# A change to a kernel

A Trainium2 kernel in raw Bass. Each change is traced through the code before it is run; then its result is given, and at the end why.

## The inputs

From the reference program:

~~~python
D_MODEL = 1024
BATCH = 1
SEQ = 256
DEPTH = 2
PLE_DIM = 256
D_FF = 2816
LN_EPS = 1e-5
DEEPNORM_ALPHA = (2 * DEPTH) ** 0.25
DEEPNORM_BETA = (8 * DEPTH) ** -0.25
MACARON_W = 0.5
RW_HEADS = 8
RW_HEAD = 64
RW_WIDTH = RW_HEADS * RW_HEAD
RW_DECAY_LORA = 64
RW_AAA_LORA = 64
RW_GATE_LORA = 160
RW_GN_EPS = 1e-5 * RW_HEAD
GLA_HEADS = 4
GLA_DK = 64
GLA_DV = 128
GLA_GATE_LORA = 16
GLA_GATE_NORM = 16.0
GLA_CHUNK = 64
GDN_HEADS = 4
GDN_DK = 128
GDN_DV = 128
GDN_CONV = 4
GDN_CHUNK = 64
HEAD_NORM_EPS = 1e-6
L2_EPS = 1e-6
N_BRANCH = 3
BRANCH_WIDTH = 512
RW_SPLITS = (RW_WIDTH, RW_WIDTH, RW_WIDTH, RW_DECAY_LORA, RW_AAA_LORA, RW_GATE_LORA)
GLA_SPLITS = (GLA_HEADS * GLA_DK, GLA_HEADS * GLA_DK, GLA_HEADS * GLA_DV, GLA_GATE_LORA, GLA_HEADS * GLA_DV)
GDN_QKV = GDN_HEADS * (2 * GDN_DK + GDN_DV)
GDN_SPLITS = (GDN_QKV, GDN_HEADS, GDN_HEADS, GDN_HEADS * GDN_DV)
RW_IN = sum(RW_SPLITS)
D_IN = sum(GROUP_SPLITS)
GRID_W = 64
CTX_LEN = 256
N_MIXERS = 2
def setup_inputs(seed=0):
    out = dict(first_inputs(seed))
    for name, value in second_inputs(seed + 1).items():
        if name != "x":
            out[name + "_2"] = value
    return out
def setup_inputs(seed=0):
    import zlib
    import numpy as np
    out = dict(_drawn_inputs(seed))
    spreads = {}
    factors = {'rw_w2': 8.0,
     'rw_a0': 8.0,
     'rw_a2': 3.638,
     'rw_k_k': 8.0,
     'rw_k_a': 8.0,
     'rw_r_k': 3.361,
     'rw_gn_g': 8.0,
     'rw_gn_b': 8.0,
     'gla_gk_w2': 8.0,
     'gla_norm_g': 8.0,
     'gdn_a_log': 3.57,
     'gdn_norm_g': 8.0,
     'ctx_2': 2.802,
     'norm_mix_w_2': 3.761,
     'attn_q_norm_2': 8.0,
     'attn_k_norm_2': 8.0,
     'hgrn_out_norm_2': 6.819,
     'norm_ffn_w_2': 3.311}
    for name, (base, spread) in spreads.items():
        noise = np.random.default_rng([zlib.crc32(name.encode()), seed]).standard_normal(out[name].shape)
        drawn = base * np.exp(spread * noise) if base else spread * noise
        out[name] = jnp.asarray(drawn.astype(out[name].dtype))
    for name, factor in factors.items():
        out[name] = (out[name] * factor).astype(out[name].dtype)
    return out
~~~

## The kernel

This version passes the check below. Parts that the changes do not touch are left out, as marked.

~~~python
from contextlib import ExitStack
import numpy as np
import concourse.bass as bass
from concourse import mybir
F32 = mybir.dt.float32
U32 = mybir.dt.uint32
ACT = mybir.ActivationFunctionType
ALU = mybir.AluOpType
AX = mybir.AxisListType
P = 128
D = 1024
KT = D // P
SEQ = 256
CTX = 256
DEPTH = 2
# ... lines 16 to 19 left out
C = 64
LEVELS = [1, 2, 4, 8, 16, 32]
RING = 3
# ... lines 23 to 31 left out
        self.wait_ge, self.sem_inc = eng.wait_ge, eng.sem_inc
    def up(self, sem, n=1):
        self.raised[sem.name] = self.raised.get(sem.name, 0) + n
        return n
    def sent(self, sem):
        return self.raised[sem.name]
    def due(self, sem, n=1):
        self.seen[sem.name] = self.seen.get(sem.name, 0) + n
        return self.seen[sem.name]
class Banks:
    def __init__(self, banks, filled, freed):
        self.banks, self.filled, self.freed = banks, filled, freed
        self.opened = self.taken = 0
    def next_free(self):
        return self.opened + 1
    def free_bank(self):
        self.opened += 1
        return self.banks[(self.opened - 1) % len(self.banks)]
    def next_filled(self):
        return self.taken + 1
    def filled_bank(self):
        self.taken += 1
        return self.banks[(self.taken - 1) % len(self.banks)]
def constants():
# ... lines 56 to 62 left out
    def pair(h, right, left):
# ... lines 64 to 67 left out
    tok = np.arange(SEQ)
# ... lines 69 to 73 left out
    at, cols, n = {}, [], 0
    for name, m in parts.items():
        at[name] = (n, m.shape[1])
# ... lines 77 to 82 left out
def two_blocks(nc, a, out):
    ctx = ExitStack()
    with ctx:
# ... lines 86 to 130 left out
        dve_bank_filled = sem("dve_bank_filled")
        dve_bank_freed = sem("dve_bank_freed")
        dve_step = sem("dve_step")
# ... lines 134 to 144 left out
        own_values_ready = sem("own_values_ready")
# ... lines 146 to 174 left out
        mix_rows_landed = sem("mix_rows_landed")
# ... lines 176 to 203 left out
        rwkv_T_ready = sem("rwkv_T_ready")
        sa_ready = sem("sa_ready")
# ... lines 206 to 212 left out
        state_ready = sem("state_ready")
        std_ready = sem("std_ready")
        sw_ready = sem("sw_ready")
        v_tok_ready = sem("v_tok_ready")
# ... lines 217 to 220 left out
        x_rows_ready = sem("x_rows_ready")
# ... lines 222 to 241 left out
        bank_all = ctx.enter_context(nc.psum_tensor("bank", [P, 8, 512], F32))
        psum = [bank_all[:, i] for i in range(8)]
        to_dve = Banks(psum[:4], dve_bank_filled, dve_bank_freed)
# ... lines 245 to 247 left out
        ctok = sb("ctok", [P, 2, D])
# ... lines 249 to 254 left out
        ident, ones, half_ones, head_sel = const("ident"), const("ones"), const("half_ones"), const("head_sel")
        identc, pick = const("identc"), const("pick")
        inclU, strictU, causal2, resets = const("inclU"), const("strictU"), const("causal2"), const("resets")
        lvlT = const("lvlT").rearrange("p (l i) -> p l i", l=len(LEVELS))
        lvl = const("lvl").rearrange("p (l i) -> p l i", l=len(LEVELS))
        rows = sb("rows", [P, P])
# ... lines 261 to 263 left out
        gnp = sb("gnp", [P, 2, 512])
# ... lines 265 to 273 left out
        arena = sb("arena", [P, arena_cols])
        def at(off, *shape):
            n = int(np.prod(shape))
            assert off + n <= arena_cols, (off, shape, arena_cols)
            v = arena[:, off:off + n]
            if len(shape) == 2:
                v = v.rearrange("p (a b) -> p a b", a=shape[0])
            if len(shape) == 3:
                v = v.rearrange("p (a b c) -> p a b c", a=shape[0], b=shape[1])
            if len(shape) == 4:
                v = v.rearrange("p (a b c d) -> p a b c d", a=shape[0], b=shape[1], c=shape[2])
            return v
# ... lines 286 to 294 left out
        def sp_program(eng):
            sp = Side(eng)
            blocks = [0]
            def load(*parts):
                n = blocks[0]
                eng.wait_ge(block_used, sp.due(block_used))
                for k0, c0, src in parts:
                    kk, w = src.shape[1], src.shape[2]
                    if k0 is None:
                        dst = ring[:, n % RING].rearrange("p k n -> p (k n)")[:, 0:kk * w].rearrange(
                            "p (k n) -> p k n", n=w)
                    else:
                        dst = ring[:, n % RING, k0:k0 + kk, c0:c0 + w]
                    eng.dma_start(dst, src).then_inc(block_landed[n % RING], 16)
# ... lines 309 to 366 left out
        class Tensor(Side):
# ... lines 368 to 372 left out
            def mm(self, o, lhsT, rhs, start=True, stop=True):
                return self.e.matmul(o, lhsT, rhs, start=start, stop=stop, skip_group_check=True)
            def turn(self, o, x, n=P):
                return self.e.transpose(o, x, ident[0:n, 0:n])
# ... lines 377 to 491 left out
        def pe_ffn7(pe, between, in_down=None):
# ... lines 493 to 499 left out
            for b in range(11):
                between(b)
                n = 11 * f + b
                chain, single, pair = psum[b % 2], psum[2], psum[3]
# ... lines 504 to 576 left out
        def act_ffn7(act, between, in_down=None, between_streams=None):
# ... lines 578 to 585 left out
            for b in range(11):
                between(b)
                n = 11 * f + b
                chain, pair = psum[b % 2], psum[3]
# ... lines 590 to 601 left out
            for half in range(2 * w.streams):
# ... lines 603 to 610 left out
                e.copy(w.kept[:, 0], banks[0][:, 0:256]).then_inc(down_kept, act.up(down_kept))
                act.wait_ge(down_kept, act.sent(down_kept))
                act.wait_ge(down_products, 7 * h + 4)
                e.copy(w.kept[:, 1], banks[3][:, 0:256]).then_inc(down_kept, act.up(down_kept))
# ... lines 615 to 641 left out
        def dve_ffn7(dve, apply, early_rows=None, in_down=None):
# ... lines 643 to 660 left out
            for b in range(11):
                n = 11 * f + b
                single, pair = psum[2], psum[3]
# ... lines 664 to 690 left out
            last = 2 * w.streams - 1
# ... lines 692 to 834 left out
        def act_ln_turn(act, l, n, tt, qs, between=None):
# ... lines 836 to 916 left out
        brT = held(4, SEQ)
        br_tok = held(2, 512)
# ... lines 919 to 921 left out
        g2a = lnp[:, 0, 512:1024]
        g2b = lnp[0:32, 1, 0:512]
# ... lines 924 to 930 left out
        def pool_mix(pool, l):
# ... lines 932 to 934 left out
            e.memset(rows[:], 0.0).then_inc(pool_step, pool.up(pool_step))
            pool.wait_ge(pool_step, pool.sent(pool_step))
            def row(r, v):
                n = v.shape[0] // P
                e.dma_start(rows[r:r + n, :], v.rearrange("(r p) -> r p", p=P)).then_inc(rows_landed, 16)
            row(MU, a["rw_mu"][l, 0:1792])
            e.dma_start(rows[MU + 14:MU + 15, 0:32], a["rw_mu"][l, 1792:1824].rearrange("(a n) -> a n", a=1)
# ... lines 942 to 947 left out
            row(GKB, a["gla_gk_b"][l])
# ... lines 949 to 955 stand in the diff
                e.dma_start(ab_par[:, j], a[n][l:l + 1, :].broadcast_to([P, 4])).then_inc(mix_rows_landed, 16)
# ... lines 957 to 959 left out
            e.dma_start(g2a, a["rw_g2"][l, 0:128, :]).then_inc(lora_landed, 16)
            e.dma_start(g2b, a["rw_g2"][l, 128:160, :]).then_inc(lora_landed, 16)
# ... lines 962 to 964 left out
        r_T = w(4, SEQ)
        vT = w(4, SEQ)
        loT = w(3, SEQ)
        sw = w(4, SEQ)
        eLx = w(4, SEQ)
        eiL = w(4, SEQ)
        sq = w(4, SEQ)
        PREP_END = w.o
# ... lines 973 to 979 stand in the diff
        bonus = small[:, 40:56]
        m = Bump(WORK)
        M4 = m(8, 4, C)
        Am = m(8, C)
        Pm = m(8, C)
        BKtok = m(2, 512)
        gn_tmp = m(512)
        Hst = m(4, 64)
# ... lines 988 to 998 stand in the diff
            pe.wait_ge(to_dve.freed, to_dve.next_free())
            bank = to_dve.free_bank()
            mm = pe.turn(bank[:, 0:P], rows[:])
# ... lines 1002 to 1012 left out
            for rows_ in (slice(0, 64), slice(64, 128)):
                for pair in range(2):
                    pe.wait_ge(to_act.freed, to_act.next_free())
                    bank = to_act.free_bank()
                    for j in range(2):
                        hp = 2 * pair + j
                        mm = pe.mm(bank[:, j * SEQ:(j + 1) * SEQ], lora_w[rows_, hp * P:(hp + 1) * P], loT[rows_, 0])
                        if j:
                            mm.then_inc(to_act.filled, 1)
# ... lines 1022 to 1029 stand in the diff
            pe.used()
            pe.wait_ge(sq_ready, pe.due(sq_ready))
            for g in range(2):
                pe.wait_ge(to_dve.freed, to_dve.next_free())
                bank = to_dve.free_bank()
                mm = pe.mm(bank[:], half_ones, sq[:, 2 * g:2 * g + 2])
# ... lines 1036 to 1044 left out
            for tt in range(2):
                mm = pe.e.transpose(bank[:, 24 * tt:24 * tt + 24], gla_lo[NARROW, tt * P:(tt + 1) * P], ident[NARROW, NARROW])
# ... lines 1047 to 1054 left out
            for hp in range(2):
                mm = pe.mm(bank[:, hp * SEQ:(hp + 1) * SEQ], gk2[:, hp * P:(hp + 1) * P], gla_lo[32:48, :])
# ... lines 1057 to 1063 stand in the diff
            pe_branch(pe, lambda: pe_turn_merged(pe, 0))
            pe_merged(pe)
# ... lines 1066 to 1076 left out
        def act_gate(act, half, tt, first=None, last=None):
            if half == tt == 0 if first is None else first:
# ... lines 1079 to 1086 left out
            if half == tt == 1 if last is None else last:
                act.sem_inc(gates_ready, act.up(gates_ready))
# ... lines 1089 to 1101 stand in the diff
                pe_tok(pe, wide4, to_dve, half * 512, 512, lambda k, t: brT[:, k, t * P:(t + 1) * P], (tt,), K=4)
            turn(0)
            blk = pe.block()
            wide4 = blk.rearrange("p k n -> p (k n)").rearrange("p (k n) -> p k n", n=D)
            pe.wait_ge(brT_ready, pe.due(brT_ready))
            product(0, 0)
            if not turn_last:
                turn(1)
            product(0, 1)
            if turn_last:
                turn(1)
            pe.wait_ge(brT_ready, pe.due(brT_ready))
            product(1, 0)
            if between:
                between()
            product(1, 1)
            pe.used()
# ... lines 1119 to 1182 left out
        def dve_mix(dve, l):
# ... lines 1184 to 1187 left out
            dve.wait_ge(to_dve.freed, dve.sent(to_dve.freed))
            dve.sem_inc(cols_free, dve.up(cols_free))
# ... lines 1190 to 1196 stand in the diff
        def act_mix(act, l):
            act_rwkv_inputs(act)
# ... lines 1199 to 1207 left out
            act.e.activation(sq[:], sq[:], ACT.Sqrt).then_inc(norm_ready, act.up(norm_ready))
            act.wait_ge(norm_ready, act.sent(norm_ready))
            for tt in range(2):
                act.wait_ge(to_act.filled, to_act.next_filled())
                bank = to_act.filled_bank()
                act.e.copy(gla_v[:, tt], bank[:]).then_inc(to_act.freed, act.up(to_act.freed))
# ... lines 1214 to 1220 left out
            act.wait_ge(to_act.filled, to_act.next_filled())
            bank = to_act.filled_bank()
# ... lines 1223 to 1234 stand in the diff
                ins = act.e.copy(gdn_T[:, 2 * g:2 * g + 2], bank[:].rearrange("p (a b) -> p a b", a=2))
                ins.then_inc(to_act.freed, act.up(to_act.freed))
# ... lines 1237 to 1245 left out
        def act_rwkv_inputs(act):
            act.wait_ge(cols_ready, act.due(cols_ready))
            act.wait_ge(lora_mixed, act.due(lora_mixed))
            act.e.activation(loT[0:64, 0], loT[0:64, 0], ACT.Tanh).then_inc(act_step, act.up(act_step))
            act.wait_ge(act_step, act.sent(act_step))
            act.e.activation(loT[:, 1], loT[:, 1], ACT.Sigmoid).then_inc(act_step, act.up(act_step))
            act.wait_ge(act_step, act.sent(act_step))
            act.e.activation(loT[0:32, 2], loT[0:32, 2], ACT.Sigmoid).then_inc(lora_in_ready, act.up(lora_in_ready))
            act.wait_ge(lora_in_ready, act.sent(lora_in_ready))
            for dst, col, ready in ((sw, W0, sw_ready), (bT, A0, a_ready)):
# ... lines 1256 to 1268 left out
                act.sem_inc(ready, act.up(ready))
            for tt in range(2):
                act.wait_ge(to_act.filled, to_act.next_filled())
                bank = to_act.filled_bank()
                act.e.copy(g_tok[:, tt], bank[:]).then_inc(to_act.freed, act.up(to_act.freed))
                act.wait_ge(to_act.freed, act.sent(to_act.freed))
            act.sem_inc(g_ready, act.up(g_ready))
        def act_rwkv_exps(act):
            act.wait_ge(L_ready, act.due(L_ready))
            act.e.activation(eiL[:], eL[:], ACT.Exp, scale=RWK_C).then_inc(act_step, act.up(act_step))
            act.wait_ge(act_step, act.sent(act_step))
            act.e.activation(eL[:], eL[:], ACT.Exp, scale=-RWK_C).then_inc(act_step, act.up(act_step))
            act.wait_ge(act_step, act.sent(act_step))
# ... lines 1282 to 1293 stand in the diff
                if tt == 0:
                    act_gate(act, 1, 1, False, False)
        def act_clear(act, x, c):
            other = CHUNKS[1 - c]
            ins = act.e.activation(x[other].rearrange("p (a n) -> p a n", n=P),
# ... lines 1299 to 1309 stand in the diff
            ins.then_inc(head_std_ready, act.up(head_std_ready))
# ... lines 1311 to 1319 stand in the diff
            groups = [tiles[0:2], tiles[2:3]] + [tiles[i:i + 2] for i in range(3, 15, 2)]
            for gi, group in enumerate(groups):
# ... lines 1322 to 1353 left out
            v.tensor_tensor(eLx[:], eL[:], sw[:], ALU.subtract).then_inc(L_ready, dve.up(L_ready))
# ... lines 1355 to 1359 left out
            v.tensor_tensor(sq[:], sw[:], sw[:], ALU.mult).then_inc(sq_ready, dve.up(sq_ready))
# ... lines 1361 to 1369 left out
            v.reciprocal(sq[:], sq[:]).then_inc(dve_step, dve.up(dve_step))
            dve.wait_ge(dve_step, dve.sent(dve_step))
            v.tensor_tensor(sw[:], sw[:], sq[:], ALU.mult).then_inc(dve_step, dve.up(dve_step))
# ... lines 1373 to 1379 left out
            v.tensor_tensor(k_T[:], k_T[:], sq[:], ALU.mult).then_inc(dve_step, dve.up(dve_step))
            dve.wait_ge(dve_step, dve.sent(dve_step))
            v.tensor_tensor(bT[:], bT[:], sw[:], ALU.mult).then_inc(dve_step, dve.up(dve_step))
            dve.wait_ge(dve_step, dve.sent(dve_step))
            for hp in range(4):
                ins = v.scalar_tensor_tensor(out=sq[:, hp], in0=r_T[:, hp], scalar=cols[:, RKR + hp:RKR + hp + 1],
                                                    in1=k_T[:, hp], op0=ALU.mult, op1=ALU.mult)
                ins.then_inc(dve_step, dve.up(dve_step))
# ... lines 1388 to 1400 stand in the diff
            dve.wait_ge(rwkv_T_ready, dve.sent(rwkv_T_ready))
# ... lines 1402 to 1406 left out
            dve.wait_ge(to_dve.freed, dve.sent(to_dve.freed))
# ... lines 1408 to 1414 stand in the diff
                bank = to_dve.filled_bank()
                v.tensor_copy(v_tok[:, tt], bank[:]).then_inc(to_dve.freed, dve.up(to_dve.freed))
                dve.wait_ge(to_dve.freed, dve.sent(to_dve.freed))
            dve.sem_inc(v_tok_ready, dve.up(v_tok_ready))
            dve.wait_ge(g_ready, dve.due(g_ready))
            for tt in range(2):
                for j in range(2):
                    dve.wait_ge(to_dve.filled, to_dve.next_filled())
                    bank = to_dve.filled_bank()
# ... lines 1424 to 1475 stand in the diff
                y3 = y.rearrange("p (h n) -> p h n", h=8)
# ... lines 1477 to 1482 left out
                ins = v.tensor_tensor(y3, y3, small[:, 8:16].unsqueeze(2).broadcast_to([P, 8, 64]), ALU.subtract)
# ... lines 1484 to 1493 stand in the diff
                dve.wait_ge(dve_step, dve.sent(dve_step))
# ... lines 1495 to 1498 left out
        def dve_head_std(dve, y3, t3, heads, n, eps):
            dve_head_var(dve, y3, t3, heads, n, eps)
            dve_head_scale(dve, y3, heads, n)
        def dve_head_var(dve, y3, t3, heads, n, eps):
# ... lines 1503 to 1505 left out
            v.tensor_reduce(small[:, 16:16 + heads], t3, AX.X, ALU.add).then_inc(dve_step, dve.up(dve_step))
            dve.wait_ge(dve_step, dve.sent(dve_step))
            if heads < 8:
                v.memset(small[:, 16 + heads:24], 0.0).then_inc(dve_step, dve.up(dve_step))
# ... lines 1510 to 1564 left out
        CHUNKS = (slice(0, C), slice(C, 2 * C))
        def pe_solve(pe, Tm, Um, Am, Pm):
# ... lines 1567 to 1574 left out
            added = {}
            for l in range(1, len(LEVELS)):
# ... lines 1577 to 1584 left out
                for b in range(2):
                    pe.wait_ge(level_product_ready, pe.due(level_product_ready))
                    if b in added:
                        pe.wait_ge(to_dve.freed, added[b])
                    pe.wait_ge(to_dve.freed, to_dve.next_free())
                    bank = to_dve.free_bank()
                    added[b] = to_dve.opened + len(to_dve.banks)
                    if l < len(LEVELS) - 1:
                        for h in range(4):
                            for r_ in CHUNKS:
                                pe.mm(bank[r_, h * C:(h + 1) * C], Um[r_, 4 * b + h], Pm[r_, 4 * b + h])
                    for h in range(4, 8):
                        for r_ in CHUNKS:
                            mm = pe.mm(bank[r_, h * C:(h + 1) * C], Pm[r_, 4 * b + h - 4], Um[r_, 4 * b + h - 4])
# ... lines 1599 to 1620 stand in the diff
                gate["bank"] = to_act.free_bank()
            gate["block"] = pe.block()
            open_gate()
            pe_tok_steps(pe, gate["block"], gate["bank"], 1, 0, 5)
# ... lines 1625 to 1712 stand in the diff
            v3 = x.rearrange("p (n t) -> p n t", t=2 * h)
# ... lines 1714 to 1729 left out
        def act_gla(act):
            for tt in range(2):
                for c, r_ in enumerate(CHUNKS):
                    act_clear(act, gv_own[tt][c], c)
                    ins = act.e.copy(gv_own[tt][c][r_], gla_v[r_, tt])
                    ins.then_inc(own_values_ready, act.up(own_values_ready))
                    act.wait_ge(own_values_ready, act.sent(own_values_ready))
# ... lines 1737 to 1760 left out
        def dve_gla(dve):
# ... lines 1762 to 1831 left out
            dve.sem_inc(state_ready, dve.up(state_ready))
            for tt in range(2):
                for c in range(2):
# ... lines 1835 to 1837 left out
                    v.tensor_copy(br_tok[r_, tt], bank[r_, :]).then_inc(to_dve.freed, dve.up(to_dve.freed))
# ... lines 1839 to 1859 left out
                    dve.sem_inc(state_ready, dve.up(state_ready))
# ... lines 1861 to 1875 left out
        def pe_gla(pe):
# ... lines 1877 to 1886 left out
            late = {}
            STEPS = (3, 2, 2, 2, 2, 2, 3)
            def late_steps(l):
                first = sum(STEPS[:l])
# ... lines 1891 to 1899 left out
            for l in range(1 + len(LEVELS)):
# ... lines 1901 to 1903 left out
                pair = []
# ... lines 1905 to 1917 left out
            pe.wait_ge(own_values_ready, pe.due(own_values_ready, 4))
            for tt in range(2):
                for c in range(2):
                    r_ = slice(64 * c, 64 * c + 64)
                    pe.wait_ge(state_ready, pe.due(state_ready))
# ... lines 1923 to 1969 left out
        def act_gdn(act):
            e = act.e
            act.wait_ge(softplus_in_ready, act.due(softplus_in_ready))
            e.copy(dspread[0:8], ident[0:8, 0:8].unsqueeze(2).broadcast_to([8, 8, P])).then_inc(act_step, act.up(act_step))
# ... lines 1974 to 2038 left out
        def dve_gdn(dve):
# ... lines 2040 to 2143 left out
            for tt in range(2):
                for c in range(2):
                    r_ = slice(64 * c, 64 * c + 64)
                    first = tt == c == 0
# ... lines 2148 to 2165 left out
                    dve.sem_inc(x_rows_ready, dve.up(x_rows_ready))
# ... lines 2167 to 2186 left out
                    dve.sem_inc(sa_ready, dve.up(sa_ready))
# ... lines 2188 to 2218 left out
                    dve.sem_inc(state_ready, dve.up(state_ready))
# ... lines 2220 to 2222 left out
        def pe_gdn(pe):
# ... lines 2224 to 2255 left out
            for tt in range(2):
                toks = slice(tt * P, (tt + 1) * P)
# ... lines 2258 to 2266 left out
                for x, t0 in enumerate((4, 0)):
                    for h in range(4):
                        for c, r_ in enumerate(CHUNKS):
                            o, ct = (4 * x + h) * C, slice(tt * P + c * C, tt * P + c * C + C)
# ... lines 2271 to 2277 left out
            for tt in range(2):
                pe.wait_ge(to_act.freed, to_act.next_free())
                gate_bank = to_act.free_bank()
                for c in range(2):
                    r_ = slice(64 * c, 64 * c + 64)
                    ct = slice(tt * P + 64 * c, tt * P + 64 * c + 64)
                    if tt or c:
                        pe.wait_ge(state_ready, pe.due(state_ready))
# ... lines 2286 to 2293 left out
                    pe.wait_ge(x_rows_ready, pe.due(x_rows_ready))
# ... lines 2295 to 2301 left out
                    pe.wait_ge(sa_ready, pe.due(sa_ready))
# ... lines 2303 to 2429 left out
        def ffn_ada(marks, product, turn):
            def between(b):
# ... lines 2432 to 2540 left out
        def dve_norm_tile(dve, s, tt, homes=None):
# ... lines 2542 to 2747 left out
        def act_attention(act):
# ... lines 2749 to 2788 left out
            def exps(u):
# ... lines 2790 to 2795 left out
                for j in range(2 if s == 0 else 4):
                    src = score_pair(u)[:, j] if s == 0 else score_pair(u)[:, j // 2, j % 2 * SEQ:(j % 2 + 1) * SEQ]
# ... lines 2798 to 2817 left out
        def dve_attention(dve):
# ... lines 2819 to 2877 left out
            def maxes(u):
                dve.wait_ge(scores_ready, u + 1)
                src = score_pair(u)
                if units[u][1]:
                    src = src.rearrange("p r (q n) -> p r q n", q=2)
# ... lines 2883 to 2964 left out
        def pe_hgrn(pe):
# ... lines 2966 to 2995 left out
            late = [None]
# ... lines 2997 to 3101 left out
        def act_hgrn(act):
            e = act.e
            def evict(dst, f=None):
                act.wait_ge(to_act.filled, to_act.next_filled())
                bank = to_act.filled_bank()
                src = bank[:] if len(dst.shape) == 2 else bank[:].rearrange("p (a t) -> p a t", a=2)
# ... lines 3108 to 3155 left out
            def decay(back, h, q_half, diff, ready):
# ... lines 3157 to 3481 left out
        def first_pe(pe):
# ... lines 3483 to 3486 left out
            for l in range(DEPTH):
                last = l == DEPTH - 1
# ... lines 3489 to 3502 left out
        def first_act(act):
# ... lines 3504 to 3507 left out
            for l in range(DEPTH):
                last = l == DEPTH - 1
# ... lines 3510 to 3614 left out
~~~

## The check

Each version is built for the chip and then run in the instruction-level simulator with its race detector on. The run must end, and the outputs must be finite and agree with the reference within bounds. A version can fail by a data race, a semaphore race, a deadlock, NaN or inf, wrong values, a read of memory that it has not written, or a refusal by the build. The simulator fills memory that was never written with NaN and refuses most reads of bytes that still belong to an earlier tile.

## Change 1, to the kernel above

~~~diff
--- before.py
+++ after.py
@@ -949,7 +949,10 @@
             e.dma_start(rows[CONV:CONV + 48, :], a["gdn_conv_w"][l].rearrange("i (r p) -> (i r) p", p=P)
                         ).then_inc(rows_landed, 16)
             for j, n in enumerate(("rw_gn_g", "rw_gn_b")):
-                e.dma_start(gnp[:, j], a[n][l:l + 1, :].broadcast_to([P, 512])).then_inc(mix_rows_landed, 16)
+                by_parity = a[n][l:l + 1, :].rearrange("a (h r n) -> a h r n", r=2, n=64)
+                for par, r_ in enumerate(CHUNKS):
+                    e.dma_start(gnp[r_, j, 0:256].rearrange("p (h n) -> p h n", n=64),
+                                by_parity[:, :, par].broadcast_to([C, 4, 64])).then_inc(mix_rows_landed, 16)
             for j, n in enumerate(("gla_norm_g", "gdn_norm_g")):
                 e.dma_start(normg[:, j], a[n][l:l + 1, :].broadcast_to([P, P])).then_inc(mix_rows_landed, 16)
             for j, n in enumerate(("gdn_a_log", "gdn_dt_bias")):
@@ -973,7 +976,9 @@
         k_T = w(4, SEQ)
         eL = w(4, SEQ)
         bT = w(4, SEQ)
-        AR = at(w.o, 4, 4, SEQ)
+        AR = at(w.o, 2, 4, SEQ)
+        Xr = at(w.o + 8 * SEQ, 256)
+        SAr = at(w.o + 8 * SEQ + 256, 256)
         w.o += 16 * SEQ
         v_tok = w(2, 512)
         g_tok = w(2, 512)
@@ -988,11 +993,6 @@
         assert m.o <= PREP_END
         Tm = ctok[:, 0, 0:8 * C].rearrange("p (h n) -> p h n", h=8)
         Um = ctok[:, 1, 0:8 * C].rearrange("p (h n) -> p h n", h=8)
-        x_homes = [brT[:].rearrange("p k t -> p (k t)"), sq[:].rearrange("p k t -> p (k t)")]
-        Xs = [x[:, 0:512] for x in x_homes]
-        SAs = [x[:, 512:1024] for x in x_homes]
-        v_flat = eiL[:].rearrange("p k t -> p (k t)")
-        v_own = [[v_flat[:, 512 * c:512 * c + 512] for c in range(2)], [ctok[:, c, 512:1024] for c in range(2)]]
         dif = eiL[:, 0:2]
         def pe_mix(pe, l):
             pe.wait_ge(rows_landed, pe.due(rows_landed, 16 * 9))
@@ -1022,8 +1022,12 @@
             for tt in range(2):
                 pe.wait_ge(to_act.freed, to_act.next_free())
                 bank = to_act.free_bank()
-                pe.mm(bank[:], loT[:, 1, tt * P:(tt + 1) * P], g2a, True, False)
-                mm = pe.mm(bank[:], loT[0:32, 2, tt * P:(tt + 1) * P], g2b, False, True)
+                for c in range(2):
+                    ct = slice(tt * P + 64 * c, tt * P + 64 * c + 64)
+                    for lo, g2 in ((loT[:, 1, ct], g2a), (loT[0:32, 2, ct], g2b)):
+                        for par, r_ in enumerate(CHUNKS):
+                            heads = g2.rearrange("p (h r n) -> p h r n", r=2, n=64)[:, :, par]
+                            mm = pe.mm(bank[r_, 256 * c:256 * c + 256], lo, heads, g2 is g2a, g2 is g2b)
                 mm.then_inc(to_act.filled, 1)
             blk = pe.block()
             pe_T(pe, blk, to_act, 0, [P] * 4)
@@ -1057,7 +1061,7 @@
                 if hp:
                     mm.then_inc(to_dve.filled, 1)
             pe_rwkv(pe)
-            pe_branch(pe, turn_last=True)
+            pe_branch(pe, turn_last=True, by_parity=True)
             pe_gla(pe)
             pe_branch(pe)
             pe_gdn(pe)
@@ -1089,13 +1093,19 @@
         def act_gates(act, half):
             for tt in range(2):
                 act_gate(act, half, tt)
-        def pe_branch(pe, between=None, turn_last=False):
+        def pe_branch(pe, between=None, turn_last=False, by_parity=False):
             def turn(tt):
                 pe.wait_ge(branch_ready, pe.due(branch_ready))
                 pe.wait_ge(to_dve.freed, to_dve.next_free())
                 bank = to_dve.free_bank()
                 for k in range(4):
-                    mm = pe.turn(bank[:, k * P:(k + 1) * P], br_tok[:, tt, k * P:(k + 1) * P])
+                    if by_parity:
+                        for c in range(2):
+                            o, i = k * P + 64 * c, 64 * (4 * c + k)
+                            for r_ in CHUNKS:
+                                mm = pe.mm(bank[r_, o:o + 64], br_tok[r_, tt, i:i + 64], ident[r_, r_])
+                    else:
+                        mm = pe.turn(bank[:, k * P:(k + 1) * P], br_tok[:, tt, k * P:(k + 1) * P])
                     if k == 3:
                         mm.then_inc(to_dve.filled, 1)
             def product(tt, half):
@@ -1190,7 +1200,7 @@
             ins = v.tensor_scalar(cols[:, OMKA:OMKA + 4], cols[:, KAR:KAR + 4], -1.0, 1.0, ALU.mult, ALU.add)
             ins.then_inc(cols_ready, dve.up(cols_ready))
             dve.wait_ge(cols_ready, dve.sent(cols_ready))
-            dve.wait_ge(mix_rows_landed, dve.due(mix_rows_landed, 16 * 6))
+            dve.wait_ge(mix_rows_landed, dve.due(mix_rows_landed, 16 * 8))
             for n, mixer in enumerate((dve_rwkv, dve_gla, dve_gdn)):
                 mixer(dve)
                 dve_branch(dve, n)
@@ -1223,12 +1233,6 @@
             act.e.copy(gdn_ab[:], bank[:, 0:48].rearrange("p (t n) -> p t n", t=2)[:, :, 16:24]
                        ).then_inc(to_act.freed, act.up(to_act.freed))
             act.wait_ge(to_act.freed, act.sent(to_act.freed))
-            act.wait_ge(rwkv_T_ready, act.due(rwkv_T_ready))
-            for c in range(2):
-                for tt in range(2):
-                    act_clear(act, v_own[tt][c], c)
-            act_clear(act, Xs[0], 0)
-            act_clear(act, SAs[0], 0)
             for g in range(6):
                 act.wait_ge(to_act.filled, to_act.next_filled())
                 bank = to_act.filled_bank()
@@ -1282,12 +1286,8 @@
             act.e.activation(eLx[:], eLx[:], ACT.Exp, scale=-RWK_C).then_inc(expL_ready, act.up(expL_ready))
             act.wait_ge(expL_ready, act.sent(expL_ready))
         def act_rwkv(act):
-            act.wait_ge(v_tok_ready, act.due(v_tok_ready))
-            act_clear(act, Xs[1], 1)
-            act_clear(act, SAs[1], 1)
             act_gate(act, 0, 1, True, False)
             for tt in range(2):
-                act_own_values(act, tt)
                 act_solve(act, Pm)
                 act_gate(act, tt, 0, False, tt == 1)
                 act_head_std(act)
@@ -1299,11 +1299,6 @@
                                    ones[other].unsqueeze(1).broadcast_to([C, 4, P]), ACT.Copy, scale=0.0)
             ins.then_inc(act_step, act.up(act_step))
             act.wait_ge(act_step, act.sent(act_step))
-        def act_own_values(act, tt):
-            for c, r_ in enumerate(CHUNKS):
-                ins = act.e.copy(v_own[tt][c][r_], v_tok[r_, tt])
-                ins.then_inc(own_values_ready, act.up(own_values_ready))
-                act.wait_ge(own_values_ready, act.sent(own_values_ready))
         def act_head_std(act):
             act.wait_ge(head_var_ready, act.due(head_var_ready))
             ins = act.e.activation(small[:, 24:32], small[:, 16:24], ACT.Sqrt)
@@ -1311,9 +1306,6 @@
             act.wait_ge(head_std_ready, act.sent(head_std_ready))
         def dve_rwkv(dve):
             v = nc.vector
-            for dst, r0 in ((AR[:, 0:1], 64), (AR[:, 1:2], 0), (AR[:, 2:3], 64), (AR[:, 3:4], 0)):
-                v.memset(dst[r0:r0 + 64], 0.0).then_inc(dve_step, dve.up(dve_step))
-                dve.wait_ge(dve_step, dve.sent(dve_step))
             tiles = [(loT, 0, 12, P), (loT, 1, 13, P), (loT, 2, 14, 32)]
             for dst, t0 in ((r_T, 0), (k_T, 4), (vT, 8)):
                 tiles += [(dst, j, t0 + j, P) for j in range(4)]
@@ -1388,13 +1380,11 @@
                 dve.wait_ge(dve_step, dve.sent(dve_step))
             dve.sem_inc(bonus_in_ready, dve.up(bonus_in_ready))
             dve.wait_ge(expL_ready, dve.due(expL_ready))
-            for par in range(2):
-                r_ = slice(64 * par, 64 * par + 64)
-                v.scalar_tensor_tensor(out=AR[r_, par], in0=sw[r_], scalar=-1.0, in1=eLx[r_],
-                                              op0=ALU.mult, op1=ALU.mult).then_inc(dve_step, dve.up(dve_step))
-                dve.wait_ge(dve_step, dve.sent(dve_step))
-                v.tensor_tensor(AR[r_, 2 + par], r_T[r_], eL[r_], ALU.mult).then_inc(dve_step, dve.up(dve_step))
-                dve.wait_ge(dve_step, dve.sent(dve_step))
+            v.scalar_tensor_tensor(out=AR[:, 0], in0=sw[:], scalar=-1.0, in1=eLx[:], op0=ALU.mult, op1=ALU.mult
+                                   ).then_inc(dve_step, dve.up(dve_step))
+            dve.wait_ge(dve_step, dve.sent(dve_step))
+            v.tensor_tensor(AR[:, 1], r_T[:], eL[:], ALU.mult).then_inc(dve_step, dve.up(dve_step))
+            dve.wait_ge(dve_step, dve.sent(dve_step))
             v.tensor_tensor(k_T[:], k_T[:], eiL[:], ALU.mult).then_inc(dve_step, dve.up(dve_step))
             dve.wait_ge(dve_step, dve.sent(dve_step))
             v.tensor_tensor(bT[:], bT[:], eiL[:], ALU.mult).then_inc(rwkv_T_ready, dve.up(rwkv_T_ready))
@@ -1408,7 +1398,7 @@
             dve.sem_inc(lora_used, dve.up(lora_used))
             dve.wait_ge(to_dve.filled, to_dve.next_filled())
             bank = to_dve.filled_bank()
-            v.tensor_copy(bonus, bank[:, 0:16]).then_inc(to_dve.freed, dve.up(to_dve.freed))
+            v.tensor_copy(bonus, bank[:, 0:32:2]).then_inc(to_dve.freed, dve.up(to_dve.freed))
             dve.wait_ge(to_dve.freed, dve.sent(to_dve.freed))
             for tt in range(2):
                 dve.wait_ge(to_dve.filled, to_dve.next_filled())
@@ -1424,52 +1414,46 @@
                     v.tensor_copy(BKtok[:, j], bank[:]).then_inc(to_dve.freed, dve.up(to_dve.freed))
                     dve.wait_ge(to_dve.freed, dve.sent(to_dve.freed))
                 dve.sem_inc(bk_tok_ready, dve.up(bk_tok_ready))
-                for q in range(2):
-                    for par in range(2):
-                        dve.wait_ge(to_dve.filled, to_dve.next_filled())
-                        bank = to_dve.filled_bank()
-                        ins = v.tensor_tensor(
-                            M4[:, 4 * q + par:4 * q + 4:2].rearrange("p g (x a) n -> p g x (a n)", x=2),
-                            bank[:].rearrange("p (g x n) -> p g x n", g=2, x=2),
-                            causal2.unsqueeze(1).unsqueeze(1).broadcast_to([P, 2, 2, 2 * C]), ALU.mult)
-                        ins.then_inc(to_dve.freed, dve.up(to_dve.freed))
-                        dve.wait_ge(to_dve.freed, dve.sent(to_dve.freed))
+                for hp in range(4):
+                    dve.wait_ge(to_dve.filled, to_dve.next_filled())
+                    bank = to_dve.filled_bank()
+                    ins = v.tensor_tensor(
+                        M4[:, 2 * hp:2 * hp + 2].rearrange("p c (x a) n -> p c x (a n)", x=2),
+                        bank[:].rearrange("p (c x n) -> p c x n", c=2, x=2),
+                        causal2.unsqueeze(1).unsqueeze(1).broadcast_to([P, 2, 2, 2 * C]), ALU.mult)
+                    ins.then_inc(to_dve.freed, dve.up(to_dve.freed))
+                    dve.wait_ge(to_dve.freed, dve.sent(to_dve.freed))
                 for b in range(2):
                     dve_solve_start(dve, Um[:, 4 * b:4 * b + 4], M4[:, 4 * b:4 * b + 4, 2])
                 dve_solve(dve, lambda b: M4[:, 4 * b:4 * b + 4, 2], Tm, Um, Am)
                 for c in range(2):
-                    r_ = slice(64 * c, 64 * c + 64)
+                    for dst, ready in ((Xr, x_rows_ready), (SAr, sa_ready)):
+                        dve.wait_ge(to_dve.filled, to_dve.next_filled())
+                        bank = to_dve.filled_bank()
+                        v.tensor_copy(dst, bank[:, 0:256]).then_inc(to_dve.freed, dve.up(to_dve.freed))
+                        dve.wait_ge(to_dve.freed, dve.sent(to_dve.freed))
+                        dve.sem_inc(ready, dve.up(ready))
+                    if (tt, c) != (1, 1):
+                        dve.wait_ge(to_dve.filled, to_dve.next_filled())
+                        bank = to_dve.filled_bank()
+                        e = P * tt + 64 * c + 63
+                        decay = eL[:, :, e:e + 1].broadcast_to([P, 4, 64])
+                        added = bank[:, 0:256].rearrange("p (a n) -> p a n", a=4)
+                        if tt == c == 0:
+                            v.tensor_tensor(Hst[:], added, decay, ALU.mult).then_inc(to_dve.freed, dve.up(to_dve.freed))
+                            dve.wait_ge(to_dve.freed, dve.sent(to_dve.freed))
+                            dve.sem_inc(state_ready, dve.up(state_ready))
+                        else:
+                            v.tensor_tensor(Hst[:], added, Hst[:], ALU.add).then_inc(to_dve.freed, dve.up(to_dve.freed))
+                            dve.wait_ge(to_dve.freed, dve.sent(to_dve.freed))
+                            ins = v.tensor_tensor(Hst[:], Hst[:], decay, ALU.mult)
+                            ins.then_inc(state_ready, dve.up(state_ready))
+                            dve.wait_ge(state_ready, dve.sent(state_ready))
                     dve.wait_ge(to_dve.filled, to_dve.next_filled())
                     bank = to_dve.filled_bank()
-                    v.tensor_copy(Xs[c][r_], bank[r_, :]).then_inc(to_dve.freed, dve.up(to_dve.freed))
+                    ins = v.tensor_copy(br_tok[:, tt, 256 * c:256 * c + 256], bank[:, 0:256])
+                    ins.then_inc(to_dve.freed, dve.up(to_dve.freed))
                     dve.wait_ge(to_dve.freed, dve.sent(to_dve.freed))
-                    dve.sem_inc(x_rows_ready, dve.up(x_rows_ready))
-                    dve.wait_ge(to_dve.filled, to_dve.next_filled())
-                    bank = to_dve.filled_bank()
-                    v.tensor_copy(SAs[c][r_], bank[r_, :]).then_inc(to_dve.freed, dve.up(to_dve.freed))
-                    dve.wait_ge(to_dve.freed, dve.sent(to_dve.freed))
-                    dve.sem_inc(sa_ready, dve.up(sa_ready))
-                    dve.wait_ge(to_dve.filled, to_dve.next_filled())
-                    bank = to_dve.filled_bank()
-                    v.tensor_copy(br_tok[r_, tt], bank[r_, :]).then_inc(to_dve.freed, dve.up(to_dve.freed))
-                    dve.wait_ge(to_dve.freed, dve.sent(to_dve.freed))
-                    if (tt, c) == (1, 1):
-                        continue
-                    dve.wait_ge(to_dve.filled, to_dve.next_filled())
-                    bank = to_dve.filled_bank()
-                    e = P * tt + 64 * c + 63
-                    decay = eL[:, :, e:e + 1].broadcast_to([P, 4, 64])
-                    added = bank[:, 0:256].rearrange("p (a n) -> p a n", a=4)
-                    if tt == c == 0:
-                        v.tensor_tensor(Hst[:], added, decay, ALU.mult).then_inc(to_dve.freed, dve.up(to_dve.freed))
-                        dve.wait_ge(to_dve.freed, dve.sent(to_dve.freed))
-                        dve.sem_inc(state_ready, dve.up(state_ready))
-                        continue
-                    v.tensor_tensor(Hst[:], added, Hst[:], ALU.add).then_inc(to_dve.freed, dve.up(to_dve.freed))
-                    dve.wait_ge(to_dve.freed, dve.sent(to_dve.freed))
-                    ins = v.tensor_tensor(Hst[:], Hst[:], decay, ALU.mult)
-                    ins.then_inc(state_ready, dve.up(state_ready))
-                    dve.wait_ge(state_ready, dve.sent(state_ready))
                 if tt:
                     dve_branch_turned(dve, 0)
                 y = br_tok[:, tt]
@@ -1484,10 +1468,11 @@
                 ins.then_inc(dve_step, dve.up(dve_step))
                 dve.wait_ge(dve_step, dve.sent(dve_step))
                 dve_head_std(dve, y3, t3, 8, 64, 64e-5)
-                v.tensor_tensor(y, y, gnp[:, 0], ALU.mult).then_inc(dve_step, dve.up(dve_step))
-                dve.wait_ge(dve_step, dve.sent(dve_step))
-                v.tensor_tensor(y, y, gnp[:, 1], ALU.add).then_inc(dve_step, dve.up(dve_step))
-                dve.wait_ge(dve_step, dve.sent(dve_step))
+                yc = y.rearrange("p (c n) -> p c n", c=2)
+                for j, op in enumerate((ALU.mult, ALU.add)):
+                    ins = v.tensor_tensor(yc, yc, gnp[:, j:j + 1, 0:256].broadcast_to([P, 2, 256]), op)
+                    ins.then_inc(dve_step, dve.up(dve_step))
+                    dve.wait_ge(dve_step, dve.sent(dve_step))
                 ins = (v.tensor_tensor(t3, v_tok[:, tt].rearrange("p (h n) -> p h n", h=8),
                                              bonus[:, 8 * tt:8 * tt + 8].unsqueeze(2).broadcast_to([P, 8, 64]), ALU.mult))
                 ins.then_inc(dve_step, dve.up(dve_step))
@@ -1599,22 +1584,27 @@
                     mm.then_inc(to_dve.filled, 1)
             pe.wait_ge(solved, pe.due(solved))
         def pe_rwkv(pe):
+            def turn_heads(bank, src, tt):
+                for c in range(2):
+                    for hp in range(4):
+                        o = 64 * (4 * c + hp)
+                        for r_ in CHUNKS:
+                            mm = pe.mm(bank[r_, o:o + 64], src[r_, hp, tt * P + 64 * c:tt * P + 64 * c + 64],
+                                       ident[r_, r_])
+                mm.then_inc(to_dve.filled, 1)
             pe.wait_ge(bonus_in_ready, pe.due(bonus_in_ready))
             pe.wait_ge(to_dve.freed, to_dve.next_free())
             bank = to_dve.free_bank()
-            for tt in range(2):
+            for n in range(4):
                 for hp in range(4):
-                    o = 8 * tt + 2 * hp
-                    mm = pe.mm(bank[:, o:o + 2], sq[:, hp, tt * P:(tt + 1) * P], head_sel)
-                    if tt and hp == 3:
-                        mm.then_inc(to_dve.filled, 1)
+                    o = 2 * (4 * n + hp)
+                    for r_ in CHUNKS:
+                        mm = pe.mm(bank[r_, o:o + 2], sq[r_, hp, n * C:(n + 1) * C], ones[r_, 0:2])
+            mm.then_inc(to_dve.filled, 1)
             for tt in range(2):
                 pe.wait_ge(to_dve.freed, to_dve.next_free())
                 bank = to_dve.free_bank()
-                for hp in range(4):
-                    mm = pe.turn(bank[:, hp * P:(hp + 1) * P], vT[:, hp, tt * P:(tt + 1) * P])
-                    if hp == 3:
-                        mm.then_inc(to_dve.filled, 1)
+                turn_heads(bank, vT, tt)
             gate = {}
             def open_gate():
                 pe.wait_ge(to_act.freed, to_act.next_free())
@@ -1625,88 +1615,58 @@
             pe.wait_ge(rwkv_T_ready, pe.due(rwkv_T_ready))
             pe.wait_ge(v_tok_ready, pe.due(v_tok_ready))
             for tt in range(2):
-                toks = slice(tt * P, (tt + 1) * P)
                 for src in (bT, k_T):
                     pe.wait_ge(to_dve.freed, to_dve.next_free())
                     bank = to_dve.free_bank()
-                    for hp in range(4):
-                        mm = pe.turn(bank[:, hp * P:(hp + 1) * P], src[:, hp, toks])
-                        if hp == 3:
-                            mm.then_inc(to_dve.filled, 1)
-                for q in range(2):
-                    if q and tt:
+                    turn_heads(bank, src, tt)
+                for hp in range(4):
+                    if hp == 2 and tt:
                         gate["block"] = pe.block()
                         open_gate()
                         pe_tok_steps(pe, gate["block"], gate["bank"], 1, 0, KT)
-                    pair = []
-                    for par in range(2):
-                        pe.wait_ge(to_dve.freed, to_dve.next_free())
-                        pair.append(to_dve.free_bank())
-                    for g in range(2):
-                        hp = 2 * q + g
+                    pe.wait_ge(to_dve.freed, to_dve.next_free())
+                    bank = to_dve.free_bank()
+                    for c in range(2):
+                        ct = slice(tt * P + 64 * c, tt * P + 64 * c + 64)
                         for x, src in enumerate((k_T, bT)):
-                            o = (2 * g + x) * 2 * C
-                            for c in range(2):
-                                ct = slice(tt * P + 64 * c, tt * P + 64 * c + 64)
-                                for par in range(2):
-                                    r_ = slice(64 * par, 64 * par + 64)
-                                    mm = pe.mm(pair[par][64 * c:64 * c + 64, o:o + 2 * C], src[r_, hp, ct],
-                                               AR[r_, par::2, hp, ct])
-                                    if g and x and c:
-                                        mm.then_inc(to_dve.filled, 1)
+                            o = (2 * c + x) * 2 * C
+                            for r_ in CHUNKS:
+                                mm = pe.mm(bank[r_, o:o + 2 * C], src[r_, hp, ct], AR[r_, :, hp, ct])
+                    mm.then_inc(to_dve.filled, 1)
                 if tt == 0:
                     pe_tok_steps(pe, gate["block"], gate["bank"], 1, 5, KT)
                 pe.wait_ge(bk_tok_ready, pe.due(bk_tok_ready))
                 pe_solve(pe, Tm, Um, Am, Pm)
-                pe.wait_ge(own_values_ready, pe.due(own_values_ready, 2))
                 open_gate()
                 for c in range(2):
-                    r_ = slice(64 * c, 64 * c + 64)
                     ct = slice(tt * P + 64 * c, tt * P + 64 * c + 64)
-                    if tt or c:
+                    late = tt or c
+                    def values(hp):
+                        return v_tok[:, tt, 64 * (4 * c + hp):64 * (4 * c + hp) + 64]
+                    def by_head(terms, then):
+                        pe.wait_ge(to_dve.freed, to_dve.next_free())
+                        bank = to_dve.free_bank()
+                        for hp in range(4):
+                            pairs = terms(hp)
+                            for i, (x, y) in enumerate(pairs):
+                                for r_ in CHUNKS:
+                                    mm = pe.mm(bank[r_, hp * 64:(hp + 1) * 64], x[r_], y[r_], i == 0, i == len(pairs) - 1)
+                        mm.then_inc(then, 1)
+                    def with_state(x, hp):
+                        return [(AR[:, x, hp, ct], Hst[:, hp])] if late else []
+                    if late:
                         pe.wait_ge(state_ready, pe.due(state_ready))
-                    pe.wait_ge(to_dve.freed, to_dve.next_free())
-                    bank = to_dve.free_bank()
-                    for h in range(8):
-                        hp, par = h // 2, h % 2
-                        o = bank[r_, h * 64:(h + 1) * 64]
-                        if tt or c:
-                            pe.mm(o, AR[:, par, hp, ct], Hst[:, hp], True, False)
-                        mm = pe.mm(o, M4[:, h, 0], v_own[tt][c][:, h * 64:(h + 1) * 64], tt == c == 0, True)
-                        if h == 7:
-                            mm.then_inc(to_dve.filled, 1)
+                    by_head(lambda hp: with_state(0, hp) + [(M4[:, 2 * hp + c, 0], values(hp))], to_dve.filled)
                     pe_tok_steps(pe, gate["block"], gate["bank"], 0, 4 * c, 4 * c + 1)
                     pe.wait_ge(x_rows_ready, pe.due(x_rows_ready))
-                    pe.wait_ge(to_dve.freed, to_dve.next_free())
-                    bank = to_dve.free_bank()
-                    for h in range(8):
-                        mm = pe.mm(bank[r_, h * 64:(h + 1) * 64], Um[:, h], Xs[c][:, h * 64:(h + 1) * 64])
-                        if h == 7:
-                            mm.then_inc(to_dve.filled, 1)
+                    by_head(lambda hp: [(Um[:, 2 * hp + c], Xr[:, hp * 64:(hp + 1) * 64])], to_dve.filled)
                     pe_tok_steps(pe, gate["block"], gate["bank"], 0, 4 * c + 1, 4 * c + 2)
                     pe.wait_ge(sa_ready, pe.due(sa_ready))
-                    pe.wait_ge(to_dve.freed, to_dve.next_free())
-                    bank = to_dve.free_bank()
-                    for h in range(8):
-                        hp, par = h // 2, h % 2
-                        o = bank[r_, h * 64:(h + 1) * 64]
-                        if tt or c:
-                            pe.mm(o, AR[:, 2 + par, hp, ct], Hst[:, hp], True, False)
-                        pe.mm(o, M4[:, h, 1], v_own[tt][c][:, h * 64:(h + 1) * 64], tt == c == 0, False)
-                        mm = pe.mm(o, M4[:, h, 3], SAs[c][:, h * 64:(h + 1) * 64], False, True)
-                        if h == 7:
-                            mm.then_inc(to_dve.filled, 1)
                     if (tt, c) != (1, 1):
-                        pe.wait_ge(to_dve.freed, to_dve.next_free())
-                        bank = to_dve.free_bank()
-                        for h in range(8):
-                            hp, par = h // 2, h % 2
-                            o = bank[64 * par:64 * par + 64, hp * 64:(hp + 1) * 64]
-                            pe.mm(o, BKtok[:, 0, h * 64:(h + 1) * 64], SAs[c][:, h * 64:(h + 1) * 64], True, False)
-                            mm = pe.mm(o, BKtok[:, 1, h * 64:(h + 1) * 64],
-                                       v_own[tt][c][:, h * 64:(h + 1) * 64], False, True)
-                            if h == 7:
-                                mm.then_inc(to_dve.filled, 1)
+                        by_head(lambda hp: [(BKtok[:, 0, 64 * (4 * c + hp):64 * (4 * c + hp) + 64], SAr[:, hp * 64:(hp + 1) * 64]),
+                                            (BKtok[:, 1, 64 * (4 * c + hp):64 * (4 * c + hp) + 64], values(hp))], to_dve.filled)
+                    by_head(lambda hp: with_state(1, hp) + [(M4[:, 2 * hp + c, 1], values(hp)),
+                                                            (M4[:, 2 * hp + c, 3], SAr[:, hp * 64:(hp + 1) * 64])], to_dve.filled)
                     pe_tok_steps(pe, gate["block"], gate["bank"], 0, 4 * c + 2, 4 * c + 4)
                 pe.used()
         def halves(x, h, forward):
~~~

### Trace

1. Hunks, in order.
- `pool_mix`: the `gnp` rows arrive by head parity in `gnp[r_, j, 0:256]`, four DMAs in place of two on `mix_rows_landed`.
- `AR` shrinks to (2, 4, SEQ); `Xr` and `SAr` are new, 256 columns each. `Xs`, `SAs`, `v_own` go.
- `g_tok` products: partition = 64·par + token, column = 256·c + 64·hp + n.
- `pe_branch(by_parity=True)`: 64x64 identity matmuls replace the turn.
- `dve_mix` wait becomes 16 * 8.
- ACT: waits on `rwkv_T_ready` and `v_tok_ready`, the clears and `act_own_values` go.
- DVE: `AR` memsets go, two whole `AR` writes, `bonus` from `bank[:, 0:32:2]`, `M4` per hp, chunk loop reordered, `gnp` broadcast.
- PE: `turn_heads`, bonus, `M4` products, and `by_head` with the state product now ahead of the output product.

2. `mix_rows_landed`: `gnp` gives 2·2 = 4, `normg` 2, `ab_par` 2, so 8 DMAs of 16. `16 * 8` agrees. The source view is [1,4,64] broadcast to [64,4,64], equal to the destination view. `CHUNKS` is assigned later in the enclosing body but read when `pool_mix` runs.

3. Space: `AR` takes 2·4·256 = 2048 columns, `Xr` 2048..2303, `SAr` 2304..2559, and `w.o += 16 * SEQ` reserves 4096. No overlap. `Xr` and `SAr` are written over all 128 partitions and 256 columns before a product reads them, behind `x_rows_ready` and `sa_ready`.

4. `g_tok`: for c=0 the order is g2a par 0 (start), g2a par 1 (start), g2b par 0 (add), g2b par 1 (add). Does par 1's start clear par 0's bits? As the Trainium skill's page on PSUM says, `first_mm` clears the bank only on the 32-partition quadrants written; par 0 is quadrants 0-1, par 1 quadrants 2-3. The c=1 starts clear bits only after c=0 has finished adding. Each parity covers [64, 256] per chunk, so the bank is full when ACT copies it.

5. Bonus: n = 2tt + c, o = 2·(4n + hp). Last trip n=3, hp=3: o = 30, columns 30..31. `0:32:2` takes 16 columns, index 8tt + 4c + hp, the order in which `bonus[:, 8 * tt:8 * tt + 8]` meets `v_tok`. `ones[r_, 0:2]` sums exactly one head's 64 channels. Layouts agree.

6. `turn_heads`: lhsT is [64 channels, 64 tokens], rhs a 64x64 identity, output `bank[r_, 64*(4c+hp)]`. That writes all 512 columns and both halves, so `v_tok` and `BKtok` copies read written bytes. Two row tiles write one bank; do they collide? Row tile 0 reaches quadrants 0-1 only and row tile 1 quadrants 2-3 only; `pe_solve` already has that shape in `Um[r_, ...]` to `bank[r_, ...]`, and the measured collision is per bank and quadrant.

7. `M4`: bank column (2c+x)·128 + 64a + i lands in `M4[:, 2hp+c, 2x+a]`: index 0 is k with `AR` 0, 1 k with `AR` 1, 2 b with `AR` 0, 3 b with `AR` 1. `by_head` uses 0, 1 and 3 and the solve uses 2, which agrees. The contents of `causal2` are left out; equal partition halves would be needed before and after the change.

8. Semaphores. `own_values_ready` loses 2 increments per tt and PE's `due(..., 2)` per tt; in GLA four copies still meet `due(own_values_ready, 4)`. `rwkv_T_ready` and `v_tok_ready` keep PE's own `due`. With ACT's `rwkv_T_ready` wait gone, its `gdn_T` copies may start earlier; the place of `gdn_T` is left out, so nothing is concluded.

9. Bank order on `to_dve`. PE per tt: bT, k_T, four hp banks, solve banks; then per chunk X, SA, state (unless (1,1)), output. DVE takes two, four, solve, then `Xr`, `SAr`, state under `if (tt, c) != (1, 1)`, output. The counts pair, so no deadlock appears here.

10. `Xr` reuse: chunk (0,1) overwrites `Xr` after its X bank is filled. Can chunk (0,0)'s Um product still read it? DVE has waited for the later X fill, and matmuls complete in program order, so no. `SAr` likewise: its rewrite follows the next SA fill, behind the previous output product.

11. `Hst`, which the reordering touches. First trip (0,0): `late` is 0, so the output product takes no `Hst` term. DVE writes `Hst` from the state bank and raises `state_ready`; nobody else reads it meanwhile.

12. Trip (0,1): `late` is 1. PE waits `state_ready`, issues X and SA, then
`by_head(lambda hp: [(BKtok[:, 0, ...` whose last matmul increments `to_dve.filled`. Next on the queue is `by_head(lambda hp: with_state(1, hp) + ...`, whose operand is `Hst[:, hp]`. DVE waits for the state bank's fill and at once runs `v.tensor_tensor(Hst[:], added, Hst[:], ALU.add)`, then the multiply by `decay`. Is the output product ordered before that write?

13. The fill DVE waited for is on the earlier state matmuls; it says nothing of matmuls behind them. DVE waits for the output bank's fill only after the whole `if` block. The removed code took the output bank first, copied `br_tok`, and only then took the state bank, so that wait went with the move.

14. Could PE's waits order the two the other way? The output bank is number n, the state n-1, SA n-2, X n-3. With four banks, `pe.wait_ge(to_dve.freed, to_dve.next_free())` asks for bank n-4, the output of (0,0), to be free. That holds long before the `Hst` add. `state_ready` is awaited again only at the next chunk's start. No edge runs in either direction, and engines are ordered by semaphores alone. Trip (1,0) repeats it; (1,1) has no state update.

15. Remaining: `by_parity` in `pe_branch` puts head 2k+par at partition 64·par + n, column k·128 + 64c + token, the usual `brT` layout. `yc` times `gnp[:, j:j + 1, 0:256]` matches (c, hp, n) too.

16. Weighing: the layout change is consistent throughout, but PE's read of `Hst` in the output product and DVE's in-place update are unordered on every schedule from chunk (0,1) of the first layer. If the write came first, values would also be wrong, since the output needs the old state; but the unordered access itself is what the race detector should meet first. The forecast is a data race on `Hst`.

Verdict before the run: it fails with a data race (chance of passing: 3 in 100).

### Result

The version failed with a data race.

~~~text
RaceCondition: Single-core race (core 0)
WRITE(arena) without proper synchronization with prior op READ(arena) which is PE instruction #1817, but this WRITE is only synchronized with PE instructions through #1816.
Prior Instruction I-2669 :  PE Matmult wait:S[dve_bank_freed]>=42 out=[dt.float32@bank_set+512:[[4096, 64], [1, 64]]] in=[dt.float32@arena_set+14608:[[26944, 64], [1, 64]], dt.float32@arena_set+21072:[[26944, 64], [1, 64]]] start_tensor_calc=True stop_tensor_calc=False tile_size=(64, 64) tile_position=(0, 0) 
Current Instruction I-18681 : DVE TensorTensor wait:S[dve_bank_filled]>=41 out=[dt.float32@arena_set+14608:[[26944, 128], [1, 256]]] in=[dt.float32@bank_set:[[4096, 128], [1, 256]], dt.float32@arena_set+14608:[[26944, 128], [1, 256]]] op=AluOpType.add  update:S[dve_bank_freed]++1
~~~

## Trying a fix

Steps 12 to 14 found it. PE #1817 is the output product's first `Hst` matmul, opening bank 42; DVE's `ALU.add` waits only for state bank 41, hence PE #1816. The repair makes this write wait for bank 42's fill.

~~~diff
--- before.py
+++ after.py
@@ -1445,4 +1445,5 @@
                             dve.sem_inc(state_ready, dve.up(state_ready))
                         else:
+                            dve.wait_ge(to_dve.filled, to_dve.next_filled())
                             v.tensor_tensor(Hst[:], added, Hst[:], ALU.add).then_inc(to_dve.freed, dve.up(to_dve.freed))
                             dve.wait_ge(to_dve.freed, dve.sent(to_dve.freed))
~~~

After `filled_bank()` takes the state bank, `next_filled()` names the output bank, whose last matmul follows every `Hst` read. PE opens that bank once the bank four earlier is free, and it already is, so no deadlock arises. The first chunk reads no `Hst` and needs no wait. The wait consumes no count. A second fault could hide in left-out places, such as where `gdn_T` lies after ACT's `rwkv_T_ready` wait went; that is the main risk. Chance of passing: 80 in 100.

The patched version passed the check.

The run confirms that DVE's wait for the output bank's fill orders every `Hst` read of that chunk before the in-place add; the patched version was not run on a chip. The patch cures the fault. The state product stays ahead of the output product on PE; the add now also waits for the output product's `M4` terms, which do not read `Hst`. Moving only the `Hst` terms ahead of the state product would need more than a move: four accumulation groups would then be open in each partition half of one bank, and each later start would clear the written bits of the groups before it in its half, so that their first `M4` term would overwrite instead of add.

## Why change 1 failed

The rule comes from the Trainium skill's architecture page: engines run independently and are ordered only by semaphores. Its tensor engine page adds that matmuls complete in program order, so a fill covers the matmuls up to its own and none behind it. Before the change the output product came first and DVE took its fill before the state bank's. A chip could read an updated state and give wrong output; not run.

The trace in hindsight. Steps 12 to 14 decided it, and they hold: fill n-1 says nothing of the matmuls behind it, and bank n only asks for n-4. The message does not name the layer or chunk of step 16, but its bank number fits only chunk (0,1) of the first layer: the `add` rules out (0,0), the `if` rules out (1,1), and the banks printed from the start of `pe_rwkv` to the state bank of (1,0) are already at least 46, more than 41. Steps 7 and 8 left `causal2` and the place of `gdn_T` open because those lines are left out. The patched version keeps the new layout and the removed ACT waits, so the simulator is satisfied on both, which settles nothing about the chip. No second fault showed.

To carry over. When a change reorders two products on PE and an in-place update on another engine, check that the update waits for an increment on the matmul that last reads the old state on PE, or on a later matmul or an explicit drain behind it; a wait on an earlier bank's fill does not cover matmuls issued after it.
